# Finer-grained preparation of the third weight unit, and an earlier schedule for the Vector engine's low-part work around the k/v block and the group loop

A Trainium2 kernel in raw Bass, reviewed for correctness before it was run.

## The reference

~~~python
import jax, jax.numpy as jnp
from jax import lax
import numpy as np
D_MODEL = 2048
BATCH = 1
SEQ = 256
DEPTH = 2
CHUNK = 64
MIX_WIDTH = D_MODEL
CONV_WIDTH = MIX_WIDTH // 2
ATTN_WIDTH = MIX_WIDTH - CONV_WIDTH
HEAD_DIM = 64
N_Q_HEADS = ATTN_WIDTH // HEAD_DIM
N_KV_HEADS = max(1, N_Q_HEADS // 8)
Q_PER_KV = N_Q_HEADS // N_KV_HEADS
KV_WIDTH = N_KV_HEADS * HEAD_DIM
CONV_K = 3
WINDOW = 128
WINDOW_CHUNKS = WINDOW // CHUNK
ROPE_THETA = 500000.0
ROPE_DIM = HEAD_DIM // 4
EPS = 1e-5
NEG_INF = -1e30
IN_SIZES = (CONV_WIDTH, CONV_WIDTH, CONV_WIDTH, CONV_WIDTH,
            ATTN_WIDTH, KV_WIDTH, KV_WIDTH, ATTN_WIDTH)
IN_COLS = sum(IN_SIZES)
IN_OFFSETS = tuple(int(o) for o in np.cumsum(IN_SIZES)[:-1])
kernel_name = "hybrid_shortconv_swa_sink_parallel_heads"
def rmsnorm(x, g):
    xf = x.astype(jnp.float32)
    xf = xf * lax.rsqrt(jnp.mean(xf * xf, axis=-1, keepdims=True) + EPS)
    return (xf * g.astype(jnp.float32)).astype(x.dtype)
def partial_rope(t, pos):
    half = ROPE_DIM // 2
    inv_freq = ROPE_THETA ** (-jnp.arange(half, dtype=jnp.float32) * 2.0 / ROPE_DIM)
    ang = pos.astype(jnp.float32)[:, None] * inv_freq[None, :]
    cos = jnp.cos(ang)[None, :, None, :]
    sin = jnp.sin(ang)[None, :, None, :]
    tf = t.astype(jnp.float32)
    t1, t2, rest = tf[..., :half], tf[..., half:ROPE_DIM], tf[..., ROPE_DIM:]
    out = jnp.concatenate([t1 * cos - t2 * sin, t2 * cos + t1 * sin, rest], axis=-1)
    return out.astype(t.dtype)
def short_conv_mixer(b_gate, c_gate, u, conv_w):
    h = c_gate * u
    s = h.shape[1]
    hp = jnp.pad(h, ((0, 0), (CONV_K - 1, 0), (0, 0)))
    y = hp[:, 0:s] * conv_w[0]
    for j in range(1, CONV_K):
        y = y + hp[:, j:j + s] * conv_w[j]
    return b_gate * y
def sliding_window_sink_attention(q, k, v, sinks):
    b, s = q.shape[0], q.shape[1]
    nc = s // CHUNK
    band_len = WINDOW_CHUNKS * CHUNK
    qc = q.reshape(b, nc, CHUNK, N_KV_HEADS, Q_PER_KV, HEAD_DIM)
    def band(t):
        tc = t.reshape(b, nc, CHUNK, N_KV_HEADS, HEAD_DIM)
        tp = jnp.pad(tc, ((0, 0), (WINDOW_CHUNKS - 1, 0), (0, 0), (0, 0), (0, 0)))
        return jnp.concatenate([tp[:, j:j + nc] for j in range(WINDOW_CHUNKS)], axis=2)
    kb, vb = band(k), band(v)
    logits = jnp.einsum('bcqkgd,bcskd->bckgqs', qc, kb).astype(jnp.float32) * (HEAD_DIM ** -0.5)
    key_chunk = (jnp.arange(nc)[:, None] - (WINDOW_CHUNKS - 1)
                 + (jnp.arange(band_len) // CHUNK)[None, :])
    valid = (key_chunk >= 0)[None, :, None, None, None, :]
    logits = jnp.where(valid, logits, NEG_INF)
    sink = sinks.astype(jnp.float32).reshape(N_KV_HEADS, Q_PER_KV)[None, None, :, :, None, None]
    m = jnp.maximum(jnp.max(logits, axis=-1, keepdims=True), sink)
    p = jnp.exp(logits - m)
    denom = jnp.sum(p, axis=-1, keepdims=True) + jnp.exp(sink - m)
    probs = (p / denom).astype(v.dtype)
    out = jnp.einsum('bckgqs,bcskd->bcqkgd', probs, vb)
    return out.reshape(b, s, ATTN_WIDTH)
def setup_inputs(seed: int = 0) -> dict:
    key = jax.random.key(seed)
    ks = jax.random.split(key, 10)
    f32 = jnp.float32
    x = jax.random.normal(ks[0], (BATCH, SEQ, D_MODEL), f32)
    norm_g = 1.0 + 0.02 * jax.random.normal(ks[1], (DEPTH, D_MODEL), f32)
    w_in = jax.random.normal(ks[2], (DEPTH, D_MODEL, IN_COLS), f32) * (D_MODEL ** -0.5)
    conv_w = jax.random.normal(ks[3], (DEPTH, CONV_K, CONV_WIDTH), f32) * (CONV_K ** -0.5)
    sinks = jax.random.normal(ks[4], (DEPTH, N_Q_HEADS), f32)
    gn_conv = 1.0 + 0.02 * jax.random.normal(ks[5], (DEPTH, CONV_WIDTH), f32)
    gn_attn = 1.0 + 0.02 * jax.random.normal(ks[6], (DEPTH, ATTN_WIDTH), f32)
    w_out = jax.random.normal(ks[7], (DEPTH, MIX_WIDTH, D_MODEL), f32) * (MIX_WIDTH ** -0.5)
    final_g = 1.0 + 0.02 * jax.random.normal(ks[8], (D_MODEL,), f32)
    return {"x": x, "norm_g": norm_g, "w_in": w_in, "conv_w": conv_w, "sinks": sinks,
            "gn_conv": gn_conv, "gn_attn": gn_attn, "w_out": w_out, "final_g": final_g}
def reference(x, norm_g, w_in, conv_w, sinks, gn_conv, gn_attn, w_out, final_g):
    b, s, _ = x.shape
    pos = jnp.arange(s, dtype=jnp.int32)
    for l in range(DEPTH):
        h = rmsnorm(x, norm_g[l])
        proj = jnp.einsum('bsd,dc->bsc', h, w_in[l])
        b_g, c_g, u, z_conv, q, k, v, z_attn = jnp.split(proj, IN_OFFSETS, axis=-1)
        y_conv = short_conv_mixer(b_g, c_g, u, conv_w[l])
        y_conv = rmsnorm(y_conv, gn_conv[l]) * jax.nn.silu(z_conv)
        q = partial_rope(q.reshape(b, s, N_Q_HEADS, HEAD_DIM), pos)
        k = partial_rope(k.reshape(b, s, N_KV_HEADS, HEAD_DIM), pos)
        v = v.reshape(b, s, N_KV_HEADS, HEAD_DIM)
        y_attn = sliding_window_sink_attention(q, k, v, sinks[l])
        y_attn = rmsnorm(y_attn, gn_attn[l]) * jax.nn.silu(z_attn)
        y = jnp.concatenate([y_conv, y_attn], axis=-1)
        x = x + jnp.einsum('bsc,cd->bsd', y, w_out[l])
    return rmsnorm(x, final_g)
_drawn_inputs = setup_inputs
def setup_inputs(seed=0):
    import zlib
    import numpy as np
    out = dict(_drawn_inputs(seed))
    spreads = {}
    factors = {'sinks': 8.0, 'gn_conv': 5.056, 'gn_attn': 4.829, 'final_g': 2.864}
    for name, (base, spread) in spreads.items():
        noise = np.random.default_rng([zlib.crc32(name.encode()), seed]).standard_normal(out[name].shape)
        drawn = base * np.exp(spread * noise) if base else spread * noise
        out[name] = __import__('jax').numpy.asarray(drawn.astype(out[name].dtype))
    for name, factor in factors.items():
        out[name] = (out[name] * factor).astype(out[name].dtype)
    return out
~~~

## The kernel before

This version passed the check below.

Parts that the change does not touch are left out, as marked.

~~~python
from contextlib import ExitStack
import concourse.bass as bass
from concourse import mybir
F32 = mybir.dt.float32
F32R = mybir.dt.float32r
ALU = mybir.AluOpType
ACT = mybir.ActivationFunctionType
AX_X = mybir.AxisListType.X
P = 128
D_MODEL, SEQ, DEPTH = 2048, 256, 2
CHUNK, HEAD = 64, 64
CONV_WIDTH = ATTN_WIDTH = D_MODEL // 2
TILES = D_MODEL // P
HALF = TILES // 2
LANES = 2
BLOCK = LANES * P
GROUPS = CONV_WIDTH // BLOCK
GROUP_BLOCKS = 6
GROUP_UNITS = 2 * GROUP_BLOCKS
OUT_BLOCKS = D_MODEL // BLOCK
LAYER_UNITS = 2 * (1 + GROUPS * GROUP_BLOCKS + OUT_BLOCKS)
LAYER_SUMS = 1 + GROUPS * GROUP_BLOCKS + 2 * OUT_BLOCKS
UNITS = DEPTH * LAYER_UNITS
SLOTS = 4
HIGH_AHEAD, LOW_AHEAD = 3, 2
QUARTERS = 4
UNIT_PARTS = (4, 2)
X_PARTS = ((0, 1), (1, 1), (2, 1), (3, 1), (4, 2), (6, 2))
EARLY_SQUARES = (6, 7)
CHUNKS = SEQ // CHUNK
NEG = -1e30
EPS = 1e-5
SCALE = HEAD ** -0.5
SWAP = [*range(8, 16), *range(0, 8), *range(16, 32)]
CONV_TAPS = 3
G_TAP, G_CONV, G_ATTN, G_SINK = 0, 6, 8, 10
GROUP_COLS = 18
NORM_AT = DEPTH * GROUPS * GROUP_COLS
FINAL_AT = NORM_AT + DEPTH * TILES
PARAMS = FINAL_AT + TILES
COS_AT, SIN_AT, IDENT_AT = 0, SEQ, 2 * SEQ
CONSTS = 2 * SEQ + P
def build(nc, x_in, weights, params_in, consts_in, out):
    with ExitStack() as ctx:
        def sb(name, shape, dt=F32):
            return ctx.enter_context(nc.sbuf_tensor(name, shape, dt))
        def ps(name, shape):
            return ctx.enter_context(nc.psum_tensor(name, shape, F32))
        def sem(name):
            return ctx.enter_context(nc.semaphore(name))
# ... lines 51 to 88 left out
        eps = small[:, 63:64]
        def group_param(layer, i, at, n):
            return params[:, bass.ds(i * GROUP_COLS + (layer * GROUPS * GROUP_COLS + at), n)]
        q_rows = buf_a[:, :, :].rearrange("p j n -> p (j n)")
# ... lines 93 to 137 left out
        x_plus_attn, x_new, x_gained, x_final = (
            sem("x_plus_attn"), sem("x_new"), sem("x_gained"), sem("x_final"))
        def unit_of_group(layer):
            return LAYER_UNITS * layer + 2
        def unit_of_out(layer):
            return LAYER_UNITS * layer + 2 + GROUPS * GROUP_UNITS
        def sum_of_group(layer):
# ... lines 145 to 153 left out
        def load_x(engine, n):
            tiles = slice(2 * X_PARTS[n][0], 2 * sum(X_PARTS[n]))
            engine.dma_start(x[:, tiles, :], x_in[:, tiles, :]).then_inc(x_landed[n], 16)
        block = ctx.enter_context(nc.Block())
        @block.sync
        def _(sp):
            def load_part(n, q):
                rows = HALF // UNIT_PARTS[n]
                sp.dma_start(raw[n][:, q * rows:(q + 1) * rows, :], weights[n, :, q * rows:(q + 1) * rows, :],
                             ).then_inc(part_landed[n][q], 16)
            load_part(0, 0)
# ... lines 165 to 172 left out
            load_part(1, 1)
            sp.dma_start(raw[2][:, :, :], weights[2]).then_inc(raw_landed[2], 16)
            sp.dma_start(consts[:, :], consts_in).then_inc(consts_landed, 16)
            sp.dma_start(raw[3][:, :, :], weights[3]).then_inc(raw_landed[3], 16)
            with sp.Fori(1, UNITS // SLOTS) as g:
                for s in range(SLOTS):
                    sp.wait_ge(lo_ready, g * SLOTS + (s + 1 - SLOTS))
                    sp.dma_start(raw[s][:, :, :],
                                 weights[bass.ds(g * SLOTS + s, 1)].rearrange("u p k n -> p (u k) n"),
                                 ).then_inc(raw_landed[s], 16)
            for b in range(OUT_BLOCKS):
                sp.wait_ge(x_final, b + 1)
                sp.dma_start(out[:, 2 * b:2 * b + 2, :], x[:, 2 * b:2 * b + 2, :]).then_inc(out_stored, 16)
            sp.wait_ge(out_stored, 16 * OUT_BLOCKS)
        @block.tensor
        def _(pe):
            def unit(step, at, i, sum_step, sum_at, moving, tile, first=True, last=True, before=None):
                pair, slot = sum_at % 2, slot_of(at)
                if first:
                    pe.wait_ge(acc_free, i * sum_step + (sum_at + 1))
                if at >= 2:
                    pe.wait_ge(hi_ready, i * step + (at + 1))
                    pe.wait_ge(lo_ready, i * step + (at + 1))
                for k in range(HALF):
                    if before:
                        before(k)
                    for lane in range(LANES):
                        cols = slice(lane * P, lane * P + P)
                        pe.matmul(acc[pair][:, lane, :], w_hi[slot][:, k, cols],
                                  moving[:, tile + k, :, :], start=first and k == 0, stop=False)
                        mm = pe.matmul(acc[pair][:, lane, SEQ:], w_lo[slot][:, k, cols],
                                       moving[:, tile + k, 0, :], start=False,
                                       stop=last and k == HALF - 1)
                mm.then_inc(units_done, 1)
            def scores_of_group(layer, kv):
                pe.wait_ge(k_ready, 4 * (layer + 1))
                for c in range(CHUNKS):
                    keys = slice(max(0, c - 1) * CHUNK, (c + 1) * CHUNK)
                    for r in range(2):
                        rows = slice(r * HEAD, r * HEAD + HEAD)
                        mm = pe.matmul(scores[:, r, c * P + (0 if c else CHUNK):(c + 1) * P],
                                       q_rows[rows, c * P:(c + 1) * P], k_dup[rows, kv, keys],
                                       start=True, stop=True)
                mm.then_inc(scores_ready, 1)
# ... lines 217 to 230 left out
            def mean(where, sums, start=True, stop=True):
                for lane in range(LANES):
                    mm = pe.matmul(where, mean_mat[:, :], sums[:, lane, :], start=start and lane == 0,
                                   stop=stop and lane == LANES - 1)
                return mm
            pe.wait_ge(mean_set, 1)
            for layer in range(DEPTH):
                for half in range(2):
                    def before_kv(k):
                        if k % 2 == 0:
                            pair, q = half * HALF // 2 + k // 2, k // 2
                            pe.wait_ge(x_low, OUT_BLOCKS * layer + pair + 1)
                            if layer == 0 and q < QUARTERS - 1:
                                pe.wait_ge(quarter_low, (QUARTERS - 1) * half + q + 1)
                            elif layer == 0:
                                pe.wait_ge(lo_ready, half + 1)
                    unit(0, LAYER_UNITS * layer + half, 0, 0, LAYER_SUMS * layer, x_hl, half * HALF,
                         half == 0, half == 1, before_kv)
                def group_unit(i, s, before=None):
                    unit(GROUP_UNITS, unit_of_group(layer) + s, i, GROUP_BLOCKS,
                         sum_of_group(layer) + s // 2, x_hl, s % 2 * HALF, s % 2 == 0, s % 2 == 1, before)
                def mean_of_x(k):
                    if k == (1 if layer == 0 else 0):
                        pe.wait_ge(x_summed, OUT_BLOCKS * (layer + 1))
                        mean(turned[:, 0:SEQ], sum_ax).then_inc(x_mean, 1)
                for s in range(2):
                    group_unit(0, s, mean_of_x if s == (1 if layer == 0 else 0) else None)
                pe.wait_ge(consts_landed, 16)
                pe.wait_ge(x_root, layer + 1)
                pe.wait_ge(v_scaled, layer + 1)
                for c in range(CHUNKS):
                    mm = pe.transpose(turned[:, c * P:(c + 1) * P], v_pad[:, c * CHUNK:c * CHUNK + P], ident)
                mm.then_inc(v_turned, 1)
                def group(i, kv, units):
                    it = i + (layer * GROUPS + 1)
                    it2 = i * 2 + (layer * GROUPS * 2 + 1)
                    for s in units:
                        group_unit(i, s)
                        if s == 3:
                            pe.wait_ge(q_ready, it)
                            scores_of_group(layer, kv)
                        if s == 5:
                            turn_probs(0, it2)
                        if s == 6:
                            pe.wait_ge(probs_back, it2)
                            turn_probs(1, it2 + 1)
                        if s == 7:
                            values(layer, kv, it2 + 1)
                with pe.Fori(0, GROUPS // 2) as i:
                    group(i, 0, range(2, GROUP_UNITS + 2))
                group(GROUPS // 2, 1, range(2, GROUP_UNITS + 2))
                group(GROUPS - 1, 1, range(2, GROUP_UNITS))
                pe.wait_ge(attn_summed, GROUPS * (layer + 1))
                pe.wait_ge(conv_summed, GROUPS * (layer + 1))
                mean(turned[:, 0:SEQ], sum_ax)
                mean(turned[:, SEQ:2 * SEQ], sum_c).then_inc(means_ready, 1)
                def out_units(i, at):
                    def before_conv(k):
                        if k == HALF - LANES:
                            pe.wait_ge(conv_split, GROUPS * (layer + 1))
                    for s in range(4):
                        pe.wait_ge(*((conv_split, GROUPS * (layer + 1) - 1) if s % 2 else
                                     (attn_split, GROUPS * (layer + 1))))
                        unit(4, unit_of_out(layer) + at * 4 + s, i, 4, sum_of_out(layer) + at * 4 + s,
                             y_hl, s % 2 * HALF, before=before_conv if s % 2 else None)
                with pe.Fori(0, OUT_BLOCKS // 2) as i:
                    out_units(i, 0)
            pe.wait_ge(x_summed, OUT_BLOCKS * (DEPTH + 1) - 1)
            mean(turned[:, 0:SEQ], sum_ax, stop=False)
            pe.wait_ge(last_squared, 1)
            mean(turned[:, 0:SEQ], buf_c, start=False).then_inc(x_mean, 1)
        @block.scalar
        def _(act):
            load_x(act, 0)
            act.dma_start(params[:, :], params_in).then_inc(params_landed, 16)
            load_x(act, 1)
            def high(step, at, i):
                slot = slot_of(at)
                if at >= SLOTS:
                    act.wait_ge(units_done, i * step + (at + 1 - SLOTS))
                act.wait_ge(raw_landed[slot], i * (16 * step // SLOTS) + 16 * (at // SLOTS + 1))
                act.activation(w_hi[slot][:, :, :], raw[slot][:, :, :], ACT.Copy).then_inc(hi_ready, 1)
            def copy_low(dst, units, sum_at):
                act.wait_ge(units_done, units)
                act.activation(dst[:, :, :], acc[sum_at % 2][:, :, SEQ:], ACT.Copy).then_inc(low_copied, 1)
            def high_x(tile, gain_at):
                for lane in range(LANES):
                    a = act.activation(x_hl[:, bass.ds(tile + lane, 1), 0, :], x[:, bass.ds(tile + lane, 1), :],
                                       ACT.Copy, scale=params[:, bass.ds(tile + (gain_at + lane), 1)])
                a.then_inc(x_high, 1)
            def root(n):
                act.wait_ge(x_mean, n)
                act.activation(rs_x[:, :], turned[:, 0:SEQ], ACT.Sqrt, bias=eps,
                               scale=CONV_WIDTH / D_MODEL).then_inc(x_root, 1)
            for t in range(TILES // 2):
                n, q = t // QUARTERS, t % QUARTERS
                act.wait_ge(part_landed[n][q * UNIT_PARTS[n] // QUARTERS], 16)
                act.activation(w_hi[n][:, 2 * q:2 * q + 2, :], raw[n][:, 2 * q:2 * q + 2, :], ACT.Copy,
                               ).then_inc(quarter_high if q < QUARTERS - 1 else hi_ready, 1)
                if t == 0:
                    act.wait_ge(params_landed, 16)
                act.wait_ge(x_landed_for(t), 16)
                high_x(2 * t, NORM_AT)
            for n in range(2, HIGH_AHEAD + 1):
                high(0, n, 0)
            for t, dst in zip(EARLY_SQUARES, (buf_a, buf_b)):
                act.activation(dst[:, :, :], x[:, 2 * t:2 * t + 2, :], ACT.Square).then_inc(early_squared, 1)
            act.wait_ge(eps_set, 1)
            for layer in range(DEPTH):
                base, first_sum = LAYER_UNITS * layer, LAYER_SUMS * layer
                if layer:
                    high(0, base + HIGH_AHEAD, 0)
                high(0, base + 1 + HIGH_AHEAD, 0)
                if layer == 0:
                    act.wait_ge(x_summed, OUT_BLOCKS)
                copy_low(buf_a, base + 2, first_sum)
                root(layer + 1)
                for s in range(2):
                    high(0, unit_of_group(layer) + s + HIGH_AHEAD, 0)
                act.wait_ge(v_turned, layer + 1)
                act.activation(v_band[:, :, :].rearrange("p c n -> p (c n)"), turned[:, :],
                               ACT.Copy).then_inc(v_ready, 1)
                def group(i, steps):
                    it = i + (layer * GROUPS + 1)
                    it2 = i * 2 + (layer * GROUPS * 2 + 1)
                    def copy(dst, j):
                        copy_low(dst, i * GROUP_UNITS + (unit_of_group(layer) + 2 * j + 2),
                                 sum_of_group(layer) + j)
                    def wait_scaled(j):
                        act.wait_ge(scaled, i * GROUP_BLOCKS + (sum_of_group(layer) + j + 1))
                    for s in steps:
                        if s == 2:
                            act.wait_ge(lo_ready, i * GROUP_UNITS + (unit_of_group(layer) + LOW_AHEAD + 1))
                            copy(buf_a, 0)
                        if s == 4:
                            copy(buf_d, 1)
                        if s == 6:
                            act.wait_ge(scores_ready, it)
                            copy(buf_a, 2)
                        if s == 8:
                            copy(buf_b, 3)
                        if s == 10:
                            act.wait_ge(attn_split, it)
                            copy(buf_a, 4)
                        if s == 12:
                            act.wait_ge(attn_squared, it)
                            copy(buf_b, 5)
                        if s == 6 or s == 7:
                            act.wait_ge(probs_turned, it2 + (s - 6))
                            act.activation(probs[s - 6][:, :, :], chunks(turned[:, :]),
                                           ACT.Copy).then_inc(probs_back, 1)
                        if s == 9:
                            act.wait_ge(attn_gated, it2 + 1)
                            act.activation(y_hl[:, bass.ds(i * 2, 2), 0, :], buf_a[:, :, :],
                                           ACT.Copy).then_inc(attn_high, 1)
                        if s < 12 or len(steps) == GROUP_UNITS:
                            high(GROUP_UNITS, unit_of_group(layer) + s + HIGH_AHEAD, i)
                        if s == 4:
                            wait_scaled(1)
                            act.activation(buf_d[:, :, :], buf_d[:, :, :], ACT.Silu).then_inc(attn_gate, 1)
                            act.wait_ge(sink_less, it)
                            act.activation(sink_exp, sink_exp, ACT.Exp).then_inc(sink_ready, 1)
                            for r in range(2):
# ... lines 394 to 400 left out
                        if s == 8:
                            act.wait_ge(attn_ready, it)
                            act.wait_ge(cu_ready, it)
                            act.activation(buf_b[:, :, :], attn2, ACT.Copy).then_inc(attn_copied, 1)
                        if s == 12:
                            wait_scaled(5)
                            act.activation(buf_b[:, :, :], buf_b[:, :, :], ACT.Silu).then_inc(conv_gate, 1)
                            act.wait_ge(conv_gated, it2 + 1)
                            act.activation(y_hl[:, bass.ds(i * 2 + HALF, 2), 0, :], buf_a[:, :, :],
                                           ACT.Copy).then_inc(conv_high, 1)
                with act.Fori(0, GROUPS - 1) as i:
                    group(i, range(2, GROUP_UNITS + 2))
# ... lines 413 to 434 left out
                high(0, unit_of_out(layer) + HIGH_AHEAD, 0)
                act.wait_ge(conv_split, GROUPS * (layer + 1))
                def out_steps(i, steps):
                    for s in steps:
                        copy_low(buf_a if s % 2 else buf_b, i * 4 + (unit_of_out(layer) + s),
# ... lines 440 to 450 left out
        def _(dve):
            def low(step, at, i):
                slot = slot_of(at)
                if at >= SLOTS:
                    dve.wait_ge(units_done, i * step + (at + 1 - SLOTS))
                dve.wait_ge(hi_ready, i * step + (at + 1))
                dve.tensor_tensor(w_lo[slot][:, :, :], raw[slot][:, :, :], w_hi[slot][:, :, :].bitcast(F32),
                                  ALU.subtract).then_inc(lo_ready, 1)
            def low_x(tile, gain_at):
                for lane in range(LANES):
                    v = dve.scalar_tensor_tensor(
                        out=x_hl[:, bass.ds(tile + lane, 1), 1, :], in0=x[:, bass.ds(tile + lane, 1), :],
                        scalar=params[:, bass.ds(tile + (gain_at + lane), 1)],
                        in1=x_hl[:, bass.ds(tile + lane, 1), 0, :].bitcast(F32),
                        op0=ALU.mult, op1=ALU.subtract)
                v.then_inc(x_low, 1)
            def low_y(tile):
                return dve.tensor_tensor(y_hl[:, bass.ds(tile, 2), 1, :], buf_a[:, :, :],
                                         y_hl[:, bass.ds(tile, 2), 0, :].bitcast(F32), ALU.subtract)
            def leave_psum(dst, step, at, i):
                dve.wait_ge(low_copied, i * step + (at + 1))
                dve.tensor_tensor(dst[:, :, :], acc[at % 2][:, :, 0:SEQ], dst[:, :, :],
                                  ALU.add).then_inc(acc_free, 1)
            def factor(dst, step, at, i, rs, then_wait=True):
                dve.wait_ge(acc_free, freed(step, at, i))
                dve.tensor_tensor(dst[:, :, :], dst[:, :, :], rs, ALU.mult).then_inc(scaled, 1)
                if then_wait:
                    dve.wait_ge(scaled, i * step + (at + 1))
            dve.memset(mean_mat[:, :], 1.0 / CONV_WIDTH).then_inc(mean_set, 1)
            dve.memset(eps, EPS).then_inc(eps_set, 1)
            for r in range(2):
                dve.memset(scores[:, r, 0:CHUNK], NEG).then_inc(acc_free, 1)
            dve.memset(conv_in[:, :, 0:CONV_TAPS - 1], 0.0).then_inc(pads_set, 1)
            dve.wait_ge(params_landed, 16)
            for t in range(TILES // 2):
                n, q = t // QUARTERS, t % QUARTERS
                if q < QUARTERS - 1:
                    dve.wait_ge(quarter_high, (QUARTERS - 1) * n + q + 1)
                else:
                    dve.wait_ge(hi_ready, n + 1)
                part = slice(2 * q, 2 * q + 2)
                dve.tensor_tensor(w_lo[n][:, part, :], raw[n][:, part, :], w_hi[n][:, part, :].bitcast(F32),
                                  ALU.subtract).then_inc(quarter_low if q < QUARTERS - 1 else lo_ready, 1)
                dve.wait_ge(x_high, t + 1)
                low_x(2 * t, NORM_AT)
            dve.wait_ge(consts_landed, 16)
            dve.wait_ge(pads_set, 1)
            def factor_of_x(n):
                dve.wait_ge(x_root, n)
                dve.reciprocal(rs_x[:, :], rs_x[:, :]).then_inc(x_rs, 1)
                dve.wait_ge(x_rs, n)
            for layer in range(DEPTH):
                base, kv_sum = LAYER_UNITS * layer, LAYER_SUMS * layer
                low(0, base + LOW_AHEAD, 0)
                low(0, base + 1 + LOW_AHEAD, 0)
                dve.memset(v_pad[:, 0:CHUNK], 0.0).then_inc(v_padded, 1)
                leave_psum(buf_a, 0, kv_sum, 0)
                factor_of_x(layer + 1)
                dve.wait_ge(v_padded, layer + 1)
                dve.wait_ge(acc_free, freed(0, kv_sum, 0))
                dve.tensor_tensor(v_pad[:, CHUNK:CHUNK + SEQ], buf_a[:, 1, :], rs_x[:, :],
                                  ALU.mult).then_inc(v_scaled, 1)
                dve.tensor_tensor(buf_a[:, 0, :], buf_a[:, 0, :], rs_x[:, :], ALU.mult).then_inc(scaled, 1)
                dve.wait_ge(scaled, kv_sum + 1)
                dve.wait_ge(v_scaled, layer + 1)
                dve.stream_shuffle(buf_b[:, 0, :], buf_a[:, 0, :], SWAP).then_inc(k_swapped, 1)
                dve.tensor_tensor(buf_a[:, 1, :], buf_a[:, 0, :], consts[:, COS_AT:COS_AT + SEQ],
                                  ALU.mult).then_inc(k_cos, 1)
                dve.wait_ge(k_swapped, layer + 1)
                dve.tensor_tensor(buf_b[:, 1, :], buf_b[:, 0, :], consts[:, SIN_AT:SIN_AT + SEQ],
                                  ALU.mult).then_inc(k_sin, 1)
                dve.wait_ge(k_cos, layer + 1)
                dve.wait_ge(k_sin, layer + 1)
                for j in range(LANES):
                    src = slice(j * HEAD, (j + 1) * HEAD)
                    for r in range(2):
                        dve.tensor_tensor(k_dup[r * HEAD:(r + 1) * HEAD, j, :], buf_a[src, 1, :],
                                          buf_b[src, 1, :], ALU.add).then_inc(k_ready, 1)
                dve.wait_ge(k_ready, 4 * (layer + 1))
                with dve.Fori(0, GROUPS) as i:
                    it = i + (layer * GROUPS + 1)
                    it2 = i * 2 + (layer * GROUPS * 2 + 1)
                    def leave(dst, j):
                        leave_psum(dst, GROUP_BLOCKS, sum_of_group(layer) + j, i)
                    def times_rs(dst, j, then_wait=True):
                        factor(dst, GROUP_BLOCKS, sum_of_group(layer) + j, i, rs_x2, then_wait)
                    for s in range(GROUP_UNITS):
                        if s == 2:
                            leave(buf_a, 0)
                            times_rs(buf_a, 0)
                            dve.wait_ge(v_turned, layer + 1)
                            dve.tensor_tensor(buf_c[:, :, :], buf_a[:, :, :], cos2, ALU.mult).then_inc(q_cos, 1)
                            dve.stream_shuffle(buf_b[:, :, :], buf_a[:, :, :], SWAP).then_inc(q_swapped, 1)
                            dve.wait_ge(q_swapped, it)
                            dve.tensor_tensor(buf_b[:, :, :], buf_b[:, :, :], sin2, ALU.mult).then_inc(q_sin, 1)
                            dve.wait_ge(q_cos, it)
                            dve.wait_ge(q_sin, it)
                            dve.tensor_tensor(q_by_lane, by_lane(buf_c), by_lane(buf_b),
                                              ALU.add).then_inc(q_ready, 1)
                        if s == 4:
                            leave(buf_d, 1)
                            times_rs(buf_d, 1, False)
                        if s == 6:
                            leave(buf_a, 2)
                            times_rs(buf_a, 2, False)
                        if s == 8:
                            leave(buf_b, 3)
                            times_rs(buf_b, 3)
                            dve.tensor_tensor(conv_in[:, :, CONV_TAPS - 1:], buf_a[:, :, :], buf_b[:, :, :],
                                              ALU.mult).then_inc(cu_ready, 1)
                            dve.wait_ge(cu_ready, it)
                            for tap, done in enumerate((tap0, tap1, tap2)):
                                for lane in range(LANES):
                                    src = conv_in[:, lane, tap:tap + SEQ]
                                    w = group_param(layer, i, G_TAP + tap * LANES + lane, 1)
                                    if tap == 0:
                                        dve.tensor_scalar(buf_c[:, lane, :], src, w, None,
                                                          ALU.mult).then_inc(done, 1)
                                    else:
                                        dve.wait_ge((tap0, tap1)[tap - 1], it2 + lane)
                                        dve.scalar_tensor_tensor(
                                            out=buf_c[:, lane, :], in0=src, scalar=w, in1=buf_c[:, lane, :],
                                            op0=ALU.mult, op1=ALU.add).then_inc(done, 1)
                        if s == 9:
                            dve.wait_ge(attn_copied, it)
                            for lane in range(LANES):
                                dve.scalar_tensor_tensor(
                                    out=buf_a[:, lane, :], in0=buf_b[:, lane, :],
                                    scalar=group_param(layer, i, G_ATTN + lane, 1), in1=buf_d[:, lane, :],
                                    op0=ALU.mult, op1=ALU.mult).then_inc(attn_gated, 1)
                            dve.wait_ge(attn_high, it)
                            low_y(i * 2).then_inc(attn_split, 1)
                        if s == 10:
                            leave(buf_a, 4)
                            times_rs(buf_a, 4)
                            dve.wait_ge(tap2, it2 + 1)
                            dve.tensor_tensor(buf_d[:, :, :], buf_a[:, :, :], buf_c[:, :, :],
                                              ALU.mult).then_inc(conv_ready, 1)
                        if s == 5:
                            dve.wait_ge(exp_ready, it)
                            dve.tensor_tensor(inv_den, row_sum, sink_exp, ALU.add).then_inc(den_ready, 1)
                            dve.wait_ge(den_ready, it)
                            dve.reciprocal(inv_den, inv_den).then_inc(inv_ready, 1)
                            dve.wait_ge(inv_ready, it)
                            for r in range(2):
                                by = inv_den[:, CHUNKS * r:CHUNKS * (r + 1)].unsqueeze(2).to_broadcast(
                                    [P, CHUNKS, P])
                                dve.tensor_tensor(probs[r][:, :, :], probs[r][:, :, :], by,
                                                  ALU.mult).then_inc(probs_ready, 1)
                        low(GROUP_UNITS, unit_of_group(layer) + s + LOW_AHEAD, i)
                        if s == 4:
                            dve.wait_ge(scores_ready, it)
                            sink = group_param(layer, i, G_SINK, 8)
                            for r in range(2):
                                dve.tensor_reduce(row_max[:, CHUNKS * r:CHUNKS * (r + 1)],
                                                  chunks(scores[:, r, :]), AX_X, ALU.max).then_inc(max_ready, 1)
                            dve.wait_ge(max_ready, it2 + 1)
                            dve.scalar_tensor_tensor(out=bound, in0=row_max, scalar=SCALE, in1=sink,
                                                     op0=ALU.mult, op1=ALU.max).then_inc(bounded, 1)
                            dve.wait_ge(bounded, it)
                            dve.tensor_scalar(neg_max, bound, -1.0, None, ALU.mult).then_inc(negated, 1)
                            dve.tensor_tensor(sink_exp, sink, bound, ALU.subtract).then_inc(sink_less, 1)
                    leave(buf_b, 5)
                    times_rs(buf_b, 5, False)
                    dve.wait_ge(conv_squared, it)
                    dve.wait_ge(conv_gate, it)
                    for lane in range(LANES):
                        dve.scalar_tensor_tensor(
                            out=buf_a[:, lane, :], in0=buf_d[:, lane, :],
                            scalar=group_param(layer, i, G_CONV + lane, 1), in1=buf_b[:, lane, :],
                            op0=ALU.mult, op1=ALU.mult).then_inc(conv_gated, 1)
                    dve.wait_ge(conv_high, it)
                    low_y(i * 2 + HALF).then_inc(conv_split, 1)
                low(0, unit_of_out(layer) + LOW_AHEAD, 0)
                leave_psum(buf_a, 0, sum_of_out(layer), 0)
                dve.wait_ge(roots_ready, layer + 1)
                dve.reciprocal(rs_ac[:, :, :], rs_ac[:, :, :]).then_inc(rs_ready, 1)
                dve.wait_ge(rs_ready, layer + 1)
                last_layer = layer == DEPTH - 1
                def out_steps(i, steps):
                    for s in steps:
                        at = sum_of_out(layer) + s - 1
                        dst = buf_a if s % 2 else buf_b
                        if s != 1:
                            leave_psum(dst, 4, at, i)
                        factor(dst, 4, at, i, rs_a2 if s % 2 else rs_c2, s % 2 == 0)
                        b = s // 2 - 1
                        done = i * 2 + (OUT_BLOCKS * layer + b + 1)
                        if s % 2 == 0:
                            tiles = x[:, bass.ds(i * 4 + 2 * b, 2), :]
                            dve.wait_ge(x_plus_attn, done)
                            dve.tensor_tensor(tiles, tiles, buf_b[:, :, :], ALU.add).then_inc(x_new, 1)
                        n = unit_of_out(layer) + s + LOW_AHEAD
                        if not isinstance(i, int) or (s < 4 and n + 4 * i < UNITS):
                            low(4, n, i)
                        if s % 2 == 0 and not last_layer:
                            dve.wait_ge(x_new, done)
                            dve.wait_ge(x_high, done + OUT_BLOCKS)
                            low_x(i * 4 + 2 * b, NORM_AT + TILES * (layer + 1))
                        if s == 4 and not isinstance(i, int):
                            leave_psum(buf_a, 4, at + 1, i)
                with dve.Fori(0, OUT_BLOCKS // 2 - 1) as i:
                    out_steps(i, range(1, 5))
                out_steps(OUT_BLOCKS // 2 - 1, range(1, 5))
            factor_of_x(DEPTH + 1)
            for b in range(OUT_BLOCKS):
                dve.wait_ge(x_gained, b + 1)
                dve.tensor_tensor(x[:, 2 * b:2 * b + 2, :], x[:, 2 * b:2 * b + 2, :], rs_x2,
                                  ALU.mult).then_inc(x_final, 1)
        @block.gpsimd
        def _(pool):
            def add_square(src, sums, squared, squares, summed, adds):
                pool.tensor_tensor(square[:, :, :], src, src, ALU.mult).then_inc(squared, 1)
                pool.wait_ge(squared, squares)
                pool.tensor_tensor(sums[:, :, :], sums[:, :, :], square[:, :, :], ALU.add).then_inc(summed, 1)
# ... lines 666 to 677 left out
            for layer in range(DEPTH):
# ... lines 679 to 683 left out
                with pool.Fori(0, GROUPS) as i:
                    it = i + (layer * GROUPS + 1)
                    pool.wait_ge(attn_copied, it)
                    add_square(buf_b[:, :, :], sum_ax, attn_squared, it, attn_summed, it)
                    pool.wait_ge(conv_ready, it)
                    add_square(buf_d[:, :, :], sum_c, conv_squared, it, conv_summed, it)
                pool.wait_ge(means_ready, layer + 1)
# ... lines 691 to 710 left out
def kernel(x, norm_g, w_in, conv_w, sinks, gn_conv, gn_attn, w_out, final_g):
# ... lines 712 to 776 left out
    args = [nc.dram_tensor("in_" + name, a.shape, mybir.dt.from_np(a.dtype), kind="ExternalInput").ap()
            for name, a in arrays.items()]
    out = nc.dram_tensor("out_t", (P, TILES, SEQ), F32, kind="ExternalOutput").ap()
# ... lines 780 to 783 left out
~~~

## The change

The change lets the tensor engine start the first group unit sooner. Weight unit 2 is split into high and low parts in two halves, and the matmuls of that unit wait for each half separately. On the Vector engine the low parts of the first two units ahead of the group loop move out of the loop: one is issued before the norm factor and the k/v work, the other right after k is ready. The loop body becomes a function over steps 2 to 13 with the conv tail as step 12, and the last group is peeled so that the low part for the output projection follows naturally.

~~~diff
--- before.py
+++ after.py
@@ -189,9 +189,9 @@
             def unit(step, at, i, sum_step, sum_at, moving, tile, first=True, last=True, before=None):
                 pair, slot = sum_at % 2, slot_of(at)
                 if first:
                     pe.wait_ge(acc_free, i * sum_step + (sum_at + 1))
-                if at >= 2:
+                if at > 2:
                     pe.wait_ge(hi_ready, i * step + (at + 1))
                     pe.wait_ge(lo_ready, i * step + (at + 1))
                 for k in range(HALF):
                     if before:
@@ -252,10 +252,16 @@
                 def mean_of_x(k):
                     if k == (1 if layer == 0 else 0):
                         pe.wait_ge(x_summed, OUT_BLOCKS * (layer + 1))
                         mean(turned[:, 0:SEQ], sum_ax).then_inc(x_mean, 1)
-                for s in range(2):
-                    group_unit(0, s, mean_of_x if s == (1 if layer == 0 else 0) else None)
+                def halves_of_weights(k):
+                    if k == 0:
+                        pe.wait_ge(quarter_low, 2 * (QUARTERS - 1) + 1)
+                    if k == HALF // 2:
+                        pe.wait_ge(lo_ready, 3)
+                for s, before in enumerate((halves_of_weights, mean_of_x) if layer == 0 else
+                                           (mean_of_x, None)):
+                    group_unit(0, s, before)
                 pe.wait_ge(consts_landed, 16)
                 pe.wait_ge(x_root, layer + 1)
                 pe.wait_ge(v_scaled, layer + 1)
                 for c in range(CHUNKS):
@@ -330,10 +336,12 @@
                 if t == 0:
                     act.wait_ge(params_landed, 16)
                 act.wait_ge(x_landed_for(t), 16)
                 high_x(2 * t, NORM_AT)
-            for n in range(2, HIGH_AHEAD + 1):
-                high(0, n, 0)
+            act.wait_ge(raw_landed[2], 16)
+            for rows, done in ((slice(0, HALF // 2), quarter_high), (slice(HALF // 2, HALF), hi_ready)):
+                act.activation(w_hi[2][:, rows, :], raw[2][:, rows, :], ACT.Copy).then_inc(done, 1)
+            high(0, 3, 0)
             for t, dst in zip(EARLY_SQUARES, (buf_a, buf_b)):
                 act.activation(dst[:, :, :], x[:, 2 * t:2 * t + 2, :], ACT.Square).then_inc(early_squared, 1)
             act.wait_ge(eps_set, 1)
             for layer in range(DEPTH):
@@ -492,20 +500,28 @@
                 dve.tensor_tensor(w_lo[n][:, part, :], raw[n][:, part, :], w_hi[n][:, part, :].bitcast(F32),
                                   ALU.subtract).then_inc(quarter_low if q < QUARTERS - 1 else lo_ready, 1)
                 dve.wait_ge(x_high, t + 1)
                 low_x(2 * t, NORM_AT)
+            for rows, above, count, done in (
+                    (slice(0, HALF // 2), quarter_high, 2 * (QUARTERS - 1) + 1, quarter_low),
+                    (slice(HALF // 2, HALF), hi_ready, 3, lo_ready)):
+                dve.wait_ge(above, count)
+                dve.tensor_tensor(w_lo[2][:, rows, :], raw[2][:, rows, :], w_hi[2][:, rows, :].bitcast(F32),
+                                  ALU.subtract).then_inc(done, 1)
             dve.wait_ge(consts_landed, 16)
             dve.wait_ge(pads_set, 1)
             def factor_of_x(n):
                 dve.wait_ge(x_root, n)
                 dve.reciprocal(rs_x[:, :], rs_x[:, :]).then_inc(x_rs, 1)
                 dve.wait_ge(x_rs, n)
             for layer in range(DEPTH):
                 base, kv_sum = LAYER_UNITS * layer, LAYER_SUMS * layer
-                low(0, base + LOW_AHEAD, 0)
+                if layer:
+                    low(0, base + LOW_AHEAD, 0)
                 low(0, base + 1 + LOW_AHEAD, 0)
                 dve.memset(v_pad[:, 0:CHUNK], 0.0).then_inc(v_padded, 1)
                 leave_psum(buf_a, 0, kv_sum, 0)
+                low(0, unit_of_group(layer) + LOW_AHEAD, 0)
                 factor_of_x(layer + 1)
                 dve.wait_ge(v_padded, layer + 1)
                 dve.wait_ge(acc_free, freed(0, kv_sum, 0))
                 dve.tensor_tensor(v_pad[:, CHUNK:CHUNK + SEQ], buf_a[:, 1, :], rs_x[:, :],
@@ -526,16 +542,17 @@
                     for r in range(2):
                         dve.tensor_tensor(k_dup[r * HEAD:(r + 1) * HEAD, j, :], buf_a[src, 1, :],
                                           buf_b[src, 1, :], ALU.add).then_inc(k_ready, 1)
                 dve.wait_ge(k_ready, 4 * (layer + 1))
-                with dve.Fori(0, GROUPS) as i:
+                low(0, unit_of_group(layer) + 1 + LOW_AHEAD, 0)
+                def group(i, steps):
                     it = i + (layer * GROUPS + 1)
                     it2 = i * 2 + (layer * GROUPS * 2 + 1)
                     def leave(dst, j):
                         leave_psum(dst, GROUP_BLOCKS, sum_of_group(layer) + j, i)
                     def times_rs(dst, j, then_wait=True):
                         factor(dst, GROUP_BLOCKS, sum_of_group(layer) + j, i, rs_x2, then_wait)
-                    for s in range(GROUP_UNITS):
+                    for s in steps:
                         if s == 2:
                             leave(buf_a, 0)
                             times_rs(buf_a, 0)
                             dve.wait_ge(v_turned, layer + 1)
@@ -596,8 +613,20 @@
                                 by = inv_den[:, CHUNKS * r:CHUNKS * (r + 1)].unsqueeze(2).to_broadcast(
                                     [P, CHUNKS, P])
                                 dve.tensor_tensor(probs[r][:, :, :], probs[r][:, :, :], by,
                                                   ALU.mult).then_inc(probs_ready, 1)
+                        if s == 12:
+                            leave(buf_b, 5)
+                            times_rs(buf_b, 5, False)
+                            dve.wait_ge(conv_squared, it)
+                            dve.wait_ge(conv_gate, it)
+                            for lane in range(LANES):
+                                dve.scalar_tensor_tensor(
+                                    out=buf_a[:, lane, :], in0=buf_d[:, lane, :],
+                                    scalar=group_param(layer, i, G_CONV + lane, 1), in1=buf_b[:, lane, :],
+                                    op0=ALU.mult, op1=ALU.mult).then_inc(conv_gated, 1)
+                            dve.wait_ge(conv_high, it)
+                            low_y(i * 2 + HALF).then_inc(conv_split, 1)
                         low(GROUP_UNITS, unit_of_group(layer) + s + LOW_AHEAD, i)
                         if s == 4:
                             dve.wait_ge(scores_ready, it)
                             sink = group_param(layer, i, G_SINK, 8)
@@ -609,20 +638,11 @@
                                                      op0=ALU.mult, op1=ALU.max).then_inc(bounded, 1)
                             dve.wait_ge(bounded, it)
                             dve.tensor_scalar(neg_max, bound, -1.0, None, ALU.mult).then_inc(negated, 1)
                             dve.tensor_tensor(sink_exp, sink, bound, ALU.subtract).then_inc(sink_less, 1)
-                    leave(buf_b, 5)
-                    times_rs(buf_b, 5, False)
-                    dve.wait_ge(conv_squared, it)
-                    dve.wait_ge(conv_gate, it)
-                    for lane in range(LANES):
-                        dve.scalar_tensor_tensor(
-                            out=buf_a[:, lane, :], in0=buf_d[:, lane, :],
-                            scalar=group_param(layer, i, G_CONV + lane, 1), in1=buf_b[:, lane, :],
-                            op0=ALU.mult, op1=ALU.mult).then_inc(conv_gated, 1)
-                    dve.wait_ge(conv_high, it)
-                    low_y(i * 2 + HALF).then_inc(conv_split, 1)
-                low(0, unit_of_out(layer) + LOW_AHEAD, 0)
+                with dve.Fori(0, GROUPS - 1) as i:
+                    group(i, range(2, GROUP_UNITS + 2))
+                group(GROUPS - 1, range(2, GROUP_UNITS + 1))
                 leave_psum(buf_a, 0, sum_of_out(layer), 0)
                 dve.wait_ge(roots_ready, layer + 1)
                 dve.reciprocal(rs_ac[:, :, :], rs_ac[:, :, :]).then_inc(rs_ready, 1)
                 dve.wait_ge(rs_ready, layer + 1)
~~~

## The check

The check is the build for the chip, then a run in the instruction-level simulator with its race detector on. The run must end, and the outputs must be finite and agree with the reference within bounds. The ways it can end:

A. it passes
B. a data race: two accesses to the same memory (SBUF, PSUM or DRAM) that nothing orders, a PSUM bank conflict among them
C. a semaphore race: a wait that different increments can meet, or an increment or clear that is not ordered with a wait and can change what the wait sees
D. deadlock or hang: instructions wait on each other for ever, whether the build finds the cycle, the simulator stops, or the run times out
E. NaN or inf turns up in an output or on the way
F. wrong values: finite, but they differ from the reference by more than the check allows
G. a read of memory that was never written or still holds another tile's data, or an access out of bounds
H. the build refuses the kernel: no space, an operand or instruction that the hardware rules do not allow, or a check of the builder such as low-precision accumulation
I. the chip stops the program with an error

## The review, before the run

**Counts for unit 2.** Units 0 and 1 leave `quarter_high` and `quarter_low` at 6, and `hi_ready` and `lo_ready` at 2. The two halves bring the quarter semaphores to 7 and the ready semaphores to 3.

The Vector engine waits for `2 * (QUARTERS - 1) + 1` = 7, then 3. The tensor engine waits for `quarter_low` 7 at k = 0 and `lo_ready` 3 at k = 4. `if at > 2` skips the general wait only for units 0, 1 and 2, and each of those has its own waits. Each semaphore keeps one incrementing engine. Safe.

**Slot 2 reuse.** SP reloads `raw[2]` after `lo_ready` 3, which the second half raises. `high` for unit 6 waits for `units_done` 3. Safe.

**`low` sequence.** Before the loop come units 4 and 5. Loop trips with s = 2..13 give units 6..17, then +12 per trip. The last group with s = 2..12 ends at `unit_of_group + 50`, which is `unit_of_out + 2`. No unit is skipped or doubled, and 12 is a multiple of the 4 slots. The conv tail still sits between the lows of s = 11 and s = 12, as before.

**Deadlock.** `low` of unit 4 needs `hi_ready` 5 and `units_done` 1. ScalarE issues `high` of unit 4 before the `copy_low` that the preceding `leave_psum` waits for. Unit 5 needs `high` of unit 5, which follows `root`, and `factor_of_x` already waits for `root`. Layer 1 has the same shape with 66 added. No cycle.

**PSUM.** The `acc_free` order is unchanged, and `mean_of_x` stays in the same unit in each layer. Safe.

**`buf_a` between the k work and the first group.** This place deserves the least trust. ScalarE enters group 0 with:

`act.wait_ge(lo_ready, i * GROUP_UNITS + (unit_of_group(layer) + LOW_AHEAD + 1))` and then `copy(buf_a, 0)`.

For layer 0, i = 0, the count is 2 + 2 + 1 = 5. Unit 4's low raises `lo_ready` to 5. In the old order that low was the first instruction of the Vector loop, after `dve.wait_ge(k_ready, 4 * (layer + 1))`. So the count of 5 also meant that the Vector engine had finished with `buf_a`.

Now `low(0, unit_of_group(layer) + LOW_AHEAD, 0)` stands right after `leave_psum(buf_a, 0, kv_sum, 0)`, before `factor_of_x`. The count of 5 arrives while all of this is still to come:
- the read of `buf_a[:, 1, :]` into `v_pad`;
- the scaling of `buf_a[:, 0, :]` in place;
- the `stream_shuffle` read;
- the cos product written to `buf_a[:, 1, :]`;
- the four `k_dup` adds that read it.

Other edges into that ScalarE copy:
- `v_turned` follows `v_scaled`, so it covers only the v read; the k operations come after it.
- `copy_low` waits for `units_done` 4. Unit 3 needs `lo_ready` 4, the x parts and `x_summed`, and nothing of k.
- `high` of units 5 and 6 depends on `units_done` 2 and 3 and on loads gated by `lo_ready` 2 and 3.

None carries `k_ready` or `k_cos`. ScalarE therefore writes both lanes of `buf_a` with nothing ordering it against the Vector engine's k reads and writes. Layer 1 repeats this with 71.

In time the two come close. After `root`, ScalarE still has two 2048-element copies and the v copy, against about ten 256-element Vector operations. The values may come out right by luck, but a detector working on ordering should report the pair. Later trips are safe, because their count comes from the s = 12 low of the previous trip, behind `low_y`. Waiting for unit 5's low at i = 0, or for `k_ready`, would restore the order.

**Build and numerics.** Integer `i` in the peeled group goes through `bass.ds` as it already does in `out_steps`. The arithmetic is unchanged, and no new read of unwritten memory appears.

Chances: A 8%, B 84%, C 2%, D 2%, E 0.5%, F 2%, G 0.5%, H 0.7%, I 0.3%.

Forecast: B.

## The result

The version failed with a data race.

~~~text
RaceCondition: Single-core race (core 0)
WRITE(buf_a) without proper synchronization with prior op READ(buf_a) which is DVE instruction #40, but this WRITE is only synchronized with DVE instructions through #37.
Prior Instruction I-4339 : DVE TensorTensor out=[dt.float32@buf_a_set+256:[[512, 128], [1, 256]]] in=[dt.float32@buf_a_set:[[512, 128], [1, 256]], dt.float32@consts_set:[[640, 128], [1, 256]]] op=AluOpType.mult  update:S[k_cos]++1
Current Instruction I-3531 : ACT Activation wait:S[units_done]>=R[Activation_tmp_3528] out=[dt.float32@buf_a_set:[[512, 128], [1, 512]]] in=[dt.float32@acc1_set+256:[[1024, 128], [512, 2], [1, 256]], 0, 1, 0] func=ActivationFunctionType.Copy  update:S[low_copied]++1
~~~

## The repair

A later version passed the same check. Against the failing version:

~~~diff
--- before.py
+++ after.py
@@ -362,19 +362,19 @@
                     it = i + (layer * GROUPS + 1)
                     it2 = i * 2 + (layer * GROUPS * 2 + 1)
                     def copy(dst, j):
                         copy_low(dst, i * GROUP_UNITS + (unit_of_group(layer) + 2 * j + 2),
                                  sum_of_group(layer) + j)
                     def wait_scaled(j):
                         act.wait_ge(scaled, i * GROUP_BLOCKS + (sum_of_group(layer) + j + 1))
                     for s in steps:
                         if s == 2:
-                            act.wait_ge(lo_ready, i * GROUP_UNITS + (unit_of_group(layer) + LOW_AHEAD + 1))
+                            act.wait_ge(lo_ready, i * GROUP_UNITS + (unit_of_group(layer) + LOW_AHEAD + 2))
                             copy(buf_a, 0)
                         if s == 4:
                             copy(buf_d, 1)
                         if s == 6:
                             act.wait_ge(scores_ready, it)
                             copy(buf_a, 2)
                         if s == 8:
                             copy(buf_b, 3)
                         if s == 10:
~~~

## Why

**The fault.** ScalarE's first group copy into `buf_a` waited for a count that the change had moved to an earlier place in the Vector engine's program. The wait itself was not edited:

`act.wait_ge(lo_ready, i * GROUP_UNITS + (unit_of_group(layer) + LOW_AHEAD + 1))`

In layer 0 on the first trip this is 0 + 2 + 2 + 1 = 5, which the low part of unit 4 raises.

Before the change, that low part was the first work of `with dve.Fori(0, GROUPS) as i:`, behind `dve.wait_ge(k_ready, 4 * (layer + 1))`. A count of 5 therefore also meant that the k work was done with `buf_a`.

The change issues it as `low(0, unit_of_group(layer) + LOW_AHEAD, 0)`, directly after `leave_psum(buf_a, 0, kv_sum, 0)`. Most of the work on `buf_a` still follows. The count kept its value and lost that meaning.

**The message, counted out.** Vector instructions without the waits, from 1:
- 5 opening memsets;
- 8 × 3 = 24 in the quarter loop, reaching 29;
- two halves of unit 2, 30 and 31;
- the low of unit 3, 32;
- the `v_pad` memset, 33;
- `leave_psum`, 34;
- the low of unit 4, 35;
- the reciprocal, 36;
- the product into `v_pad`, 37;
- the scaling of `buf_a[:, 0, :]`, 38;
- the shuffle, 39;
- the cosine product, 40.

Number 40 is the named read, with `update:S[k_cos]++1`. Number 37 carries `v_scaled`. ScalarE reaches it through `v_turned`, since the tensor engine waits for `v_scaled` before its transposes. The `lo_ready` wait reaches only 35.

So 38, 39 and 40 are unordered against the copy. So are the four `k_dup` adds, 42 to 45, which read lane 1.

The write is the first-trip copy for j = 0. Its wait value sits in a register, as in a loop, and it reads acc1. Layer 0's first group sum is 1, which is odd. Layer 1's is 42, which would use acc0.

**The repair.** One line changes: `LOW_AHEAD + 1` becomes `LOW_AHEAD + 2`. The first-trip count is now 6 in layer 0 and 72 in layer 1, which is the low of unit 5 or 71. That is `low(0, unit_of_group(layer) + 1 + LOW_AHEAD, 0)`, which stands after `dve.wait_ge(k_ready, 4 * (layer + 1))`.

The four adds wait for `k_cos` and `k_sin`, and `k_sin` comes behind `k_swapped`. A count of 6 therefore stands behind every k access to `buf_a`. This is a real ordering edge and cures the fault; it does not merely quiet the checker.

On later trips the wait moves from the previous trip's s = 12 low (17 on the second trip) to its s = 13 low (18). Both come after the conv tail, so those trips were already ordered by the code. The repair contains no unrelated line.

**Not settled.** The message names one pair. Whether the copy would have overwritten live values, and whether layer 1 would also have been reported, is not run. Why the tool names 40 rather than 38 is not shown.

## On a chip

The hazard is real on a chip: if ScalarE's copy lands before the k operations finish, k can be built wholly or partly from the q projection's low part, or the k writes can replace part of that copy, and the attention is then wrong. The page "Trainium Architecture — The Big Picture" of the Trainium skill says that engines run in parallel and that unsynchronised access to the same memory is a real hazard. Whether the timing would let it happen is shown by nothing here.

## The review in hindsight

The forecast was right, and so was the cause. What decided it was asking which Vector instruction now raises `lo_ready` to 5 and what still follows it. The review then closed the other routes from the Vector engine to that copy: `v_turned`, `units_done`, and the `high` calls.

Its statement that `v_turned` "covers only the v read" is what the tool reports as "through #37". The named read is in its list as the cos product. It also gave the order that the repair takes up, "Waiting for unit 5's low at i = 0".

Its remark that values may come out right by luck remains untested. No flaw in the argument shows.

## What to carry to other kernels

When an instruction that raises a counting semaphore is moved earlier, list every wait that this count satisfies, on all engines, and ask what else the count used to prove. A wait may guard a buffer that the incrementing instruction never touches, only because of where that instruction stood in program order. Work out the first trip separately: here the later trips were ordered by the previous trip's tail, and only the trip fed from the moved prologue was open.
